# A change to a kernel

A Trainium2 kernel in raw Bass. Each change is traced through the code before it is run; then its result is given, and at the end why.

## The inputs

From the reference program:

~~~python
D_MODEL = 2048
BATCH = 1
SEQ = 256
DEPTH = 1
CHUNK = 64
WINDOW = 128
WINDOW_CHUNKS = WINDOW // CHUNK
ATTN_WIDTH = D_MODEL // 2
ATTN_HEAD_DIM = 64
ATTN_HEADS = ATTN_WIDTH // ATTN_HEAD_DIM
ATTN_KV_HEADS = max(1, ATTN_HEADS // 8)
ATTN_KV_WIDTH = ATTN_KV_HEADS * ATTN_HEAD_DIM
RET_WIDTH = D_MODEL - ATTN_WIDTH
RET_HEADS = 4
RET_HEAD_DIM = RET_WIDTH // RET_HEADS
D_MIX = ATTN_WIDTH + RET_WIDTH
D_FF = ((8 * D_MODEL // 3 + 255) // 256) * 256
ROPE_BASE = 10000.0
EPS = 1e-6
IN_SPLITS = (ATTN_WIDTH, ATTN_KV_WIDTH, ATTN_KV_WIDTH, RET_WIDTH, RET_WIDTH, RET_WIDTH, RET_WIDTH)
D_IN = sum(IN_SPLITS)
kernel_name = 'hybrid_swa_sink_retention_macaron'
_drawn_inputs = setup_inputs
def setup_inputs(seed: int = 0) -> dict:
    key = jax.random.key(seed)
    ks = jax.random.split(key, 16)
    def normal(k, shape, scale):
        return jax.random.normal(k, shape, jnp.float32) * scale
    return {
        'x': normal(ks[0], (BATCH, SEQ, D_MODEL), 1.0),
        'norm_ffn1_w': 1.0 + normal(ks[1], (DEPTH, D_MODEL), 0.02),
        'ffn1_w_gate': normal(ks[2], (DEPTH, D_MODEL, D_FF), D_MODEL ** -0.5),
        'ffn1_w_up': normal(ks[3], (DEPTH, D_MODEL, D_FF), D_MODEL ** -0.5),
        'ffn1_w_down': normal(ks[4], (DEPTH, D_FF, D_MODEL), D_FF ** -0.5),
        'norm_mix_w': 1.0 + normal(ks[5], (DEPTH, D_MODEL), 0.02),
        'w_in': normal(ks[6], (DEPTH, D_MODEL, D_IN), D_MODEL ** -0.5),
        'attn_sinks': normal(ks[7], (DEPTH, ATTN_HEADS), 1.0),
        'ret_gn_w': 1.0 + normal(ks[8], (DEPTH, RET_WIDTH), 0.02),
        'w_out': normal(ks[9], (DEPTH, D_MIX, D_MODEL), D_MIX ** -0.5),
        'norm_ffn2_w': 1.0 + normal(ks[10], (DEPTH, D_MODEL), 0.02),
        'ffn2_w_gate': normal(ks[11], (DEPTH, D_MODEL, D_FF), D_MODEL ** -0.5),
        'ffn2_w_up': normal(ks[12], (DEPTH, D_MODEL, D_FF), D_MODEL ** -0.5),
        'ffn2_w_down': normal(ks[13], (DEPTH, D_FF, D_MODEL), D_FF ** -0.5),
        'norm_final_w': 1.0 + normal(ks[14], (D_MODEL,), 0.02),
    }
def setup_inputs(seed=0):
    import zlib
    import numpy as np
    out = dict(_drawn_inputs(seed))
    spreads = {}
    factors = {'norm_ffn1_w': 5.322,
     'norm_mix_w': 3.399,
     'attn_sinks': 171.817,
     'ret_gn_w': 64.432,
     'norm_ffn2_w': 32.869,
     'norm_final_w': 21.64}
    for name, (base, spread) in spreads.items():
        noise = np.random.default_rng([zlib.crc32(name.encode()), seed]).standard_normal(out[name].shape)
        drawn = base * np.exp(spread * noise) if base else spread * noise
        out[name] = __import__('jax').numpy.asarray(drawn.astype(out[name].dtype))
    for name, factor in factors.items():
        out[name] = (out[name] * factor).astype(out[name].dtype)
    return out
~~~

## The kernel

This version passes the check below. Parts that the changes do not touch are left out, as marked.

~~~python
from contextlib import ExitStack
import numpy as np
import concourse.bass as bass
from concourse import mybir
P = 128
D = 2048
SEQ = 256
T = SEQ // P
KT = D // P
F = 5632
W = 512
NF = F // W
ND = D // W
D_IN = 5376
WI = 448
NI = D_IN // WI
CH = 64
HD = 64
# ... lines 19 to 22 left out
RD = 256
A_K, A_V, R_Q, R_V, R_G = 1024, 1152, 1280, 3328, 4352
EPS = 1e-6
RAW = 4
LEAD = 4
HALF = 2 * W
G_FFN = [0, 3 * NF + NI + 4]
G_IN = 3 * NF
G_OUT = G_IN + NI
HALVES = 8 * (G_FFN[1] + 3 * NF)
X_FFN = [2, 2 + 4 * NF + 8]
X_OUT = 2 + 4 * NF
FFN1, MIX, FFN2, FINAL = range(4)
ALU = mybir.AluOpType
ACT = mybir.ActivationFunctionType
AX = mybir.AxisListType
# ... lines 39 to 41 left out
def build(nc, x_d, norms_d, g1, u1, d1, w_in, sinks_d, gn_d, w_out, g2, u2, d2, fw_d, ident_d, cos_d, sin_d,
          decay_d, out_d):
    ffn_w = [(g1, u1, d1), (g2, u2, d2)]
    with ExitStack() as ctx:
        def sb(name, shape, dt=F32, stack=ctx):
            return stack.enter_context(nc.sbuf_tensor(name, shape, dt))
        def sem(name):
            return ctx.enter_context(nc.semaphore(name))
# ... lines 50 to 53 left out
        w_hi = sb("w_hi", [P, LEAD, 2, W], F32R)
        w_lo = sb("w_lo", [P, LEAD, 2, W], F32R)
        proj = sb("proj", [P, T, D_IN])
        attT_hi = sb("attT_hi", [P, KT // 2, SEQ], F32R)
        attT_lo = sb("attT_lo", [P, KT // 2, SEQ], F32R)
# ... lines 59 to 67 left out
        sq = sb("sq", [P, 4, T, ND])
        ms = sb("ms", [P, 4, T])
        ms_eps = sb("ms_eps", [P, 4, T])
        rstd = sb("rstd", [P, 4, T])
        minus_half = sb("minus_half", [P, T])
        with ExitStack() as ffn:
            sg = sb("sg", [P, T, W], F32, ffn)
            h = sb("h", [P, T, W], F32, ffn)
            hT_hi = sb("hT_hi", [P, 4, SEQ], F32R, ffn)
            hT_lo = sb("hT_lo", [P, 4, SEQ], F32R, ffn)
# ... lines 78 to 88 left out
        neg_m = sb("neg_m", [P, T * QUAD])
        sink_m = sb("sink_m", [P, T * QUAD])
        sink_e = sb("sink_e", [P, T * QUAD])
# ... lines 92 to 97 stand in the diff
        rkT = probs[:].rearrange("p t h c -> p (t h c)")[:, 2 * SEQ:4 * SEQ].rearrange("p (k s) -> p k s", k=2)
# ... lines 99 to 104 stand in the diff
        gn_rstd = sb("gn_rstd", [P, RH, T])
        ps = ctx.enter_context(nc.psum_tensor("ps", [P, 8, W], F32))
        B_GATE, B_UP, B_DOWN = 0, 2, 4
        raw_loaded = [sem(f"raw_loaded{s}") for s in range(RAW)]
        x_loaded = [sem(f"x_loaded{n}") for n in range(ND)]
        consts_loaded = sem("consts_loaded")
        mix_consts = sem("mix_consts")
        fw_loaded = sem("fw_loaded")
        hi_ready = sem("hi_ready")
        lo_ready = sem("lo_ready")
        half_used = sem("half_used")
# ... lines 116 to 118 left out
        sq_ready = sem("sq_ready")
        ms_added = sem("ms_added")
        ms_ready = sem("ms_ready")
        rstd_ready = sem("rstd_ready")
# ... lines 123 to 127 left out
        hT_lo_ready = sem("hT_lo_ready")
        x_added = sem("x_added")
# ... lines 130 to 132 left out
        kT_ready = sem("kT_ready")
# ... lines 134 to 165 left out
        gn_ready = sem("gn_ready")
        y_raw_ready = sem("y_raw_ready")
        y_ready = sem("y_ready")
# ... lines 169 to 175 stand in the diff
            return ap.bitcast(F32)
        def rot_view(half, head):
            qk = proj[:, :, R_Q:R_V].rearrange("p t (q h d) -> p t q h d", q=2, h=RH)
            return qk[:, :, :, head, half * (RD // 2):(half + 1) * (RD // 2)]
        @block.sync
        def _(sp):
            def load(g, s, src, width=W):
                if not (isinstance(g, int) and g == 0):
                    sp.wait_ge(lo_ready, 8 * g + 2 * s - 6)
                dst = raw[:, s, :].rearrange("p (k c) -> p k c", k=4)[:, :, 0:width]
                sp.dma_start(dst, src).then_inc(raw_loaded[s], 16)
            def rows(w, r0, c0, width=W):
                return w[bass.ds(r0, 4 * P), bass.ds(c0, width)].rearrange("(k p) c -> p k c", p=P)
            def load_ffn_in(f, g, i, loaded=0):
                for part in range(2):
                    for s in range(4):
                        if 4 * part + s >= loaded:
                            load(g + part, s, rows(ffn_w[f][part], 4 * P * s, i * W))
            def load_ffn_down(f, g, i):
                for s in range(4):
                    load(g, s, rows(ffn_w[f][2], i * W, s * W))
            def load_ffn(f):
                load_ffn_in(f, G_FFN[f], 0, 2 * (f == 0))
                if f == 0:
                    for t, t_d in ((sinks, sinks_d), (gn_w, gn_d), (cos, cos_d), (sin, sin_d), (decay, decay_d)):
# ... lines 201 to 207 stand in the diff
                    load_ffn_down(f, g + 2, i - 1)
                load_ffn_down(f, G_FFN[f] + 3 * NF - 1, NF - 1)
            xv = x_d.rearrange("(t p) c -> p t c", p=P)
            sp.dma_start(ident[:], ident_d).then_inc(consts_loaded, 16)
            sp.dma_start(norms[:], norms_d).then_inc(consts_loaded, 16)
            for n in range(ND):
                sp.dma_start(x[:, :, n * W:(n + 1) * W], xv[:, :, n * W:(n + 1) * W]).then_inc(x_loaded[n], 16)
# ... lines 215 to 217 left out
            with sp.Fori(0, NI) as b:
                for s in range(4):
                    load(b + G_IN, s, rows(w_in, 4 * P * s, b * WI, WI), WI)
            for part in range(2):
                for n in range(ND):
                    for u in range(2):
                        s = 2 * (n % 2) + u
                        load(G_OUT + 2 * part + n // 2, s, rows(w_out, D // 2 * part + 4 * P * u, n * W))
            load_ffn(1)
# ... lines 227 to 234 stand in the diff
            def half(g, k, a_hi, a_lo, kt, bank, first, last, width=W):
                pe.wait_ge(lo_ready, 8 * g + (k + 1))
                for j in range(2):
                    for t in range(T):
                        out = ps[:, bank + t, 0:width]
                        xh, xl = (a[:, kt + j, t * P:(t + 1) * P] for a in (a_hi, a_lo))
                        wh, wl = (w[:, k % LEAD, j, 0:width] for w in (w_hi, w_lo))
                        pe.matmul(out, xh, wh, start=first and j == 0, stop=False)
                        pe.matmul(out, xh, wl, start=False, stop=False)
                        mm = pe.matmul(out, xl, wh, start=False, stop=last and j == 1)
                mm.then_inc(half_used, 1)
            def turn(bank, col, src):
                return pe.transpose(ps[0:src.shape[1], bank, col:col + P], src, ident[:])
            def turn_x(norm, n):
                if norm == FFN1:
                    pe.wait_ge(x_loaded[n], 16)
                else:
                    pe.wait_ge(x_added, {MIX: X_FFN[0] + 4 * (NF - 1), FFN2: X_OUT + 4}[norm] + n + 1)
                bank = (B_GATE, B_UP, B_DOWN, B_UP)[n]
                if n == 3:
                    pe.wait_ge(xT_lo_ready, 4 * norm + 2)
                elif n == 0 and norm == MIX:
                    pe.wait_ge(silu_done, T * NF)
                elif n == 1 and norm == MIX:
                    pe.wait_ge(h_ready, T * NF)
# ... lines 260 to 265 left out
                for j in range(4):
                    for t in range(T):
                        kt = 4 * n + j
                        mm = turn(bank + j // 2, (j % 2) * SEQ + t * P, x[:, t, kt * P:(kt + 1) * P])
                mm.then_inc(xT_turned, 1)
            def wide(norm, g, bank, width=W, h_of=None):
                for k in range(8):
                    if norm is not None and k % 2 == 0:
                        pe.wait_ge(xT_lo_ready, 4 * norm + k // 2 + 1)
                    half(g, k, xT_hi, xT_lo, 2 * k, bank, k == 0, k == 7, width)
                    if norm is not None and bank == B_GATE and k in (1, 3):
                        turn_x(norm, (k + 3) // 2)
                    if h_of is not None and k == 1:
                        turn_h(*h_of)
            def turn_h(f, i, bank=B_DOWN):
                c = 11 * f + i
                pe.wait_ge(h_ready, 2 * c + 2)
                if bank == B_DOWN:
                    pe.wait_ge(x_added, 4 * i + (X_FFN[f] - 1))
                for b in range(2):
                    for j in range(2):
# ... lines 287 to 319 stand in the diff
                pe.wait_ge(kT_in_ready, quad)
                for t in range(T):
                    for hh in range(QUAD):
                        for c in range(2):
                            n = CH if t == 0 and c == 0 else 2 * CH
                            mm = pe.matmul(ps[c * CH:(c + 1) * CH, B_DOWN + 2 + t, hh * P:hh * P + n],
                                           qT[:, t, hh * P + c * CH:hh * P + (c + 1) * CH],
                                           kT[:, t, c, 0:n], start=True, stop=True)
                mm.then_inc(logits_ready, 1)
            def weigh(quad):
# ... lines 330 to 332 left out
                for t in range(T):
                    for hh in range(QUAD):
                        for c in range(2):
                            col = (t * QUAD + hh) * HD
                            mm = pe.matmul(ps[c * CH:(c + 1) * CH, B_DOWN + 2, col:col + HD],
                                           probsT[:, t, hh * P + c * CH:hh * P + (c + 1) * CH],
                                           v[:, t, c, :], start=True, stop=True)
                mm.then_inc(pv_done, 1)
            def in_projection():
                def pair(i, quad=None):
                    for e in range(2):
                        pe.wait_ge(proj_ready, 2 * i + (e + 1))
                        for k in range(8):
# ... lines 346 to 350 left out
                            if quad is not None and (e, k) == (0, 1):
                                pe.wait_ge(kT_ready, 3)
                                pe.wait_ge(q_in_ready, quad)
                                for t in range(T):
                                    for hh in range(QUAD):
                                        mm = turn(B_DOWN + t, hh * P, q_in[:, t, hh * HD:(hh + 1) * HD])
                                mm.then_inc(q_turned, 1)
                            if quad is not None and (e, k) == (0, 3):
                                logits(quad)
                            if quad is not None and (e, k) == (1, 0):
                                pe.wait_ge(probs_ready, quad)
                                for t in range(T):
                                    for hh in range(QUAD):
                                        mm = turn(B_DOWN + t, hh * P, probs[:, t, hh, :])
                                mm.then_inc(probs_turned, 1)
                            if quad is not None and (e, k) == (1, 2):
                                weigh(quad)
                            if quad is not None and (e, k) == (1, 5):
                                pe.wait_ge(att_ready, quad)
                                for k2 in range(2):
                                    for t in range(T):
                                        mm = turn(B_DOWN + 3, k2 * SEQ + t * P, att[:, t, k2 * P:(k2 + 1) * P])
                                mm.then_inc(att_turned, 1)
                with pe.Fori(0, 2) as i:
                    pair(i)
                pe.wait_ge(proj_ready, 2 + 3)
                for g in range(KV):
# ... lines 378 to 384 stand in the diff
                pe.wait_ge(rot, 6 * (hd + 1))
                pe.wait_ge(proj_ready, 2 + NI)
                if hd:
                    pe.wait_ge(rqT_ready, hd)
                    pe.wait_ge(rkT_ready, hd)
                for qk in range(2):
                    for dt in range(2):
                        for t in range(T):
                            c0 = R_Q + qk * RH * RD + hd * RD + dt * P
                            mm = turn(B_GATE + qk, dt * SEQ + t * P, proj[:, t, c0:c0 + P])
                mm.then_inc(rqk_turned, 1)
            def retention_scores(hd):
# ... lines 397 to 400 left out
                for m in range(T):
                    for dt in range(2):
                        mm = pe.matmul(ps[:, B_UP, 2 * P * m:2 * P * m + SEQ - m * P], rkT[:, dt, m * P:(m + 1) * P],
                                       rqT[:, dt, m * P:SEQ], start=dt == 0, stop=dt == 1)
                mm.then_inc(scores_done, 1)
            def retention_out(hd):
# ... lines 407 to 409 left out
                for t in range(T):
                    for m in range(t + 1):
                        c0 = 2 * P * m + (t - m) * P
                        mm = pe.matmul(ps[:, B_UP + 1, t * RD:(t + 1) * RD], scores[:, c0:c0 + P],
                                       proj[:, m, R_V + hd * RD:R_V + (hd + 1) * RD], start=m == 0, stop=m == t)
                mm.then_inc(ret_done, 1)
            def retention_turn(hd):
                pe.wait_ge(y_ready, hd + 1)
                for k2 in range(2):
                    for t in range(T):
                        mm = turn(B_UP, k2 * SEQ + t * P, y[:, t, k2 * P:(k2 + 1) * P])
                mm.then_inc(y_turned, 1)
            pe.wait_ge(consts_loaded, 32)
            turn_x(FFN1, 0)
# ... lines 424 to 430 stand in the diff
                    if n == 0:
                        pe.wait_ge(attT_lo_ready, 1 + k + 1)
                    if n >= 2 and k == 0:
                        pe.wait_ge(x_added, X_OUT + n - 1)
                    half(G_OUT, q, attT_hi, attT_lo, 2 * k, B_DOWN + 2 * (n % 2), k == 0, k == 3)
                else:
                    if n == 0:
                        pe.wait_ge(retT_lo_ready, k + 1)
                    if k == 0:
# ... lines 440 to 452 stand in the diff
            ffn(1)
        @block.scalar
        def _(act):
            def split(g, k, first=False):
                g, k = g + k // 8, k % 8
                s = k // 2
                if not first:
                    act.wait_ge(half_used, 8 * g + (k + 1 - LEAD))
                if k % 2 == 0:
                    act.wait_ge(raw_loaded[s], 16 * g + 16)
                dst = w_hi[:, k % LEAD, :, :].rearrange("p k c -> p (k c)")
                act.activation(dst, raw[:, s, (k % 2) * HALF:(k % 2 + 1) * HALF], ACT.Copy).then_inc(hi_ready, 1)
            def position(g, k):
                if not (isinstance(g, int) and 8 * g + k + LEAD >= HALVES):
                    split(g, k + LEAD)
            def xT(norm, n):
                act.wait_ge(xT_turned, 4 * norm + n + 1)
                bank = (B_GATE, B_UP, B_DOWN, B_UP)[n]
                for j in range(4):
                    kt = 4 * n + j
# ... lines 473 to 485 stand in the diff
                    act.activation(junk[:, t, :], x[:, t, n * W:(n + 1) * W], ACT.Square,
                                   accum_out=sq[:, norm, t, n:n + 1]).then_inc(sq_ready, 1)
            def silu(f, g, i):
                act.wait_ge(half_used, 8 * g + 8)
                for t in range(T):
                    if not (isinstance(i, int) and f == 0):
# ... lines 492 to 501 stand in the diff
                for k in range(16):
                    position(g0, k)
                    if k in (1, 3):
                        xT((FFN1, FFN2)[f], (k + 3) // 2)
                    if k in (2, 3, 4, 5) and (f == 0 or k > 3):
                        squares((FFN1, FFN2)[f], k - 2)
# ... lines 508 to 514 stand in the diff
                        if k == 1:
# ... lines 516 to 523 stand in the diff
                        if k in (3, 5):
                            xT(MIX, (k - 3) // 2)
                            squares(MIX, (k - 3) // 2)
                        if k == 7:
                            for n in (2, 3):
# ... lines 529 to 535 stand in the diff
                for t in range(T):
                    a = act.activation(proj[:, t, bass.ds(b * WI, WI)], ps[:, bank + t, 0:WI], ACT.Copy,
                                       scale=rstd[:, MIX, t:t + 1])
                a.then_inc(proj_ready, 1)
            def in_pair(i, j=None):
                for k in range(16):
                    position(2 * i + G_IN, k)
                    if k == 7:
                        proj_out(2 * i, B_GATE)
# ... lines 545 to 548 left out
                    if k == 1:
                        act.wait_ge(q_turned, j + 1)
                        act.activation(qT.rearrange("p t c -> p (t c)"),
                                       ps[0:HD, B_DOWN:B_DOWN + 2, :].rearrange("p t c -> p (t c)"),
                                       ACT.Copy).then_inc(qT_ready, 1)
# ... lines 554 to 564 left out
                    if k == 8:
                        act.wait_ge(probs_turned, j + 1)
                        act.activation(probsT[:, 0, :], ps[:, B_DOWN, :], ACT.Copy).then_inc(probsT_a, 1)
                    if k == 13:
                        act.wait_ge(att_turned, j + 1)
                        act.activation(attT_hi[:, bass.ds(2 * j, 2), :], ps[:, B_DOWN + 3, :].rearrange(
                            "p (k s) -> p k s", k=2), ACT.Copy).then_inc(attT_hi_ready, 1)
            act.wait_ge(consts_loaded, 32)
            act.sem_inc(proj_ready, 2)
            for n in range(2):
                xT(FFN1, n)
# ... lines 576 to 578 left out
            act.wait_ge(rstd_ready, MIX + 1)
            with act.Fori(0, 2) as i:
                in_pair(i)
            with act.Fori(0, NQ) as j:
# ... lines 583 to 590 stand in the diff
                    gate = proj[:, :, R_G + hd * RD:R_G + (hd + 1) * RD]
# ... lines 592 to 599 stand in the diff
                        act.wait_ge(y_turned, hd)
# ... lines 601 to 607 stand in the diff
                        a = act.activation(xT_hi[:, 8 + 2 * hd + k2, :], ps[:, B_UP, k2 * SEQ:(k2 + 1) * SEQ],
                                           ACT.Copy, scale=gn_w[:, 2 * hd + k2:2 * hd + k2 + 1])
                    a.then_inc(retT_hi_ready, 1)
                if q in (22, 26):
# ... lines 612 to 617 stand in the diff
                g, k = g + k // 8, k % 8
                dve.wait_ge(hi_ready, 8 * g + (k + 1))
                flat = "p k c -> p (k c)"
                dve.tensor_tensor(w_lo[:, k % LEAD, :, :].rearrange(flat),
                                  raw[:, k // 2, (k % 2) * HALF:(k % 2 + 1) * HALF],
                                  f32(w_hi[:, k % LEAD, :, :].rearrange(flat)), ALU.subtract).then_inc(lo_ready, 1)
            def position(g, k):
                if not (isinstance(g, int) and 8 * g + k + LEAD >= HALVES):
                    split(g, k + LEAD)
            def xT(norm, n):
                dve.wait_ge(xT_hi_ready, 4 * norm + n + 1)
                bank = (B_GATE, B_UP, B_DOWN, B_UP)[n]
                for j in range(4):
                    kt = 4 * n + j
                    a = dve.scalar_tensor_tensor(out=xT_lo[:, kt, :],
                                                 in0=ps[:, bank + j // 2, (j % 2) * SEQ:(j % 2 + 1) * SEQ],
# ... lines 634 to 644 stand in the diff
                for t in range(T):
                    dve.wait_ge(silu_done, 2 * i + (22 * f + t + 1))
                    if not (isinstance(i, int) and f == 0) and t == 0:
                        dve.wait_ge(hT_turned, 2 * i + 22 * f)
# ... lines 649 to 660 stand in the diff
                for t in range(T):
                    xb = x[:, t, n * W:(n + 1) * W]
                    a = dve.scalar_tensor_tensor(out=xb, in0=ps[:, B_DOWN + 2 * (n % 2) + t, :], scalar=scale,
                                                 in1=xb, op0=ALU.mult, op1=ALU.add)
                a.then_inc(x_added, 1)
            def ffn(f):
                g0 = G_FFN[f]
                for k in range(16):
                    position(g0, k)
                    if k in (1, 3):
                        xT((FFN1, FFN2)[f], (k + 3) // 2)
                    if k == 5:
                        mean_square((FFN1, FFN2)[f])
# ... lines 674 to 680 stand in the diff
                        if k == 1:
                            hT(f, i - 1)
                        if k == 15:
# ... lines 684 to 697 stand in the diff
                    if f == 0 and k == 7:
# ... lines 699 to 704 stand in the diff
                    if j is None:
                        continue
                    if k == 3:
                        dve.wait_ge(logits_ready, j + 1)
                        first = ps[0:CH, B_DOWN + 2, :].rearrange("p (h c) -> p h c", h=QUAD)
                        dve.memset(first[:, :, CH:2 * CH], -3.0e38).then_inc(soft, 1)
                        dve.wait_ge(soft, 4 * j + 1)
                        dve.tensor_reduce(lmax[:], ps[:, B_DOWN + 2:B_DOWN + 4, :].rearrange(
                            "p t (h c) -> p (t h) c", h=QUAD), AX.X, ALU.max).then_inc(soft, 1)
# ... lines 714 to 718 left out
                        dve.tensor_tensor(sink_m[:], sinks[:, bass.ds(8 * j, 8)], neg_m[:],
                                          ALU.add).then_inc(sink_m_ready, 1)
                    if k == 8:
                        dve.wait_ge(sink_e_ready, j + 1)
                        dve.tensor_tensor(den2[:], den[:], sink_e[:], ALU.add).then_inc(soft, 1)
# ... lines 724 to 726 left out
                        dve.tensor_copy(probsT[:, 1, :], ps[:, B_DOWN + 1, :]).then_inc(probsT_b, 1)
                    if k == 10:
                        dve.wait_ge(pv_done, j + 1)
                        dve.wait_ge(soft, 4 * j + 4)
                        dve.tensor_tensor(att[:].rearrange("p t (h d) -> p (t h) d", h=QUAD),
                                          ps[:, B_DOWN + 2, :].rearrange("p (h d) -> p h d", d=HD),
                                          rden[:].unsqueeze(2).to_broadcast([P, T * QUAD, HD]),
                                          ALU.mult).then_inc(att_ready, 1)
# ... lines 735 to 740 left out
            dve.sem_inc(x_added, X_FFN[0])
# ... lines 742 to 749 left out
            dve.tensor_scalar(neg_sinks[:], sinks[:], -1.0, None, ALU.mult).then_inc(neg_sinks_ready, 1)
# ... lines 751 to 754 left out
            turned = ps[0:HD, B_DOWN, :].rearrange("p (g t c) -> p g t c", g=KV, t=T)
            dve.tensor_copy(kT_all[:, :, :, 1, :], turned).then_inc(kT_ready, 1)
            dve.tensor_copy(kT_all[:, :, :, 0, 0:CH], turned[:, :, :, 0:CH]).then_inc(kT_ready, 1)
            dve.tensor_copy(kT_all[:, :, 1, 0, CH:2 * CH], turned[:, :, 0, CH:2 * CH]).then_inc(kT_ready, 1)
            dve.wait_ge(neg_sinks_ready, 1)
            with dve.Fori(0, NQ) as j:
                in_pair(j + 2, j)
            for q in range(32):
# ... lines 763 to 777 stand in the diff
                        dve.bn_stats(stats[:, hd, t, :], ps[:, B_UP + 1, t * RD:(t + 1) * RD]).then_inc(stats_done, 1)
                    for t in range(T):
# ... lines 780 to 785 left out
                    for t in range(T):
                        dve.scalar_tensor_tensor(out=y_raw[:, t, :], in0=ps[:, B_UP + 1, t * RD:(t + 1) * RD],
# ... lines 788 to 794 stand in the diff
                        a = dve.scalar_tensor_tensor(
                            out=xT_lo[:, 8 + 2 * hd + k2, :], in0=ps[:, B_UP, k2 * SEQ:(k2 + 1) * SEQ],
                            scalar=gn_w[:, 2 * hd + k2:2 * hd + k2 + 1], in1=f32(xT_hi[:, 8 + 2 * hd + k2, :]),
                            op0=ALU.mult, op1=ALU.subtract)
                    a.then_inc(retT_lo_ready, 1)
# ... lines 800 to 819 stand in the diff
                if again:
                    pool.wait_ge(q_turned, j)
                    pool.wait_ge(v_in_ready, j)
# ... lines 823 to 828 stand in the diff
                if again:
                    pool.wait_ge(pv_done, j)
# ... lines 831 to 833 left out
            def rotate(hd):
                t1, t2 = rot_view(0, hd), rot_view(1, hd)
                c, s = (a[:].unsqueeze(2).to_broadcast([P, T, 2, RD // 2]) for a in (cos, sin))
                step = 6 * hd
                if hd:
                    pool.wait_ge(rot, step)
                pool.tensor_tensor(rot_a, t1, s, ALU.mult).then_inc(rot, 1)
                pool.tensor_tensor(rot_b, t2, s, ALU.mult).then_inc(rot, 1)
                pool.wait_ge(rot, step + 2)
                pool.tensor_tensor(t1, t1, c, ALU.mult).then_inc(rot, 1)
                pool.tensor_tensor(t2, t2, c, ALU.mult).then_inc(rot, 1)
                pool.wait_ge(rot, step + 4)
                pool.tensor_tensor(t1, t1, rot_b, ALU.subtract).then_inc(rot, 1)
                pool.tensor_tensor(t2, t2, rot_a, ALU.add).then_inc(rot, 1)
            def rsqrt_of_head(hd):
                pool.wait_ge(mv_ready, T * (hd + 1))
                pool.tensor_scalar(var_eps[:, hd, :], mv[:, hd, :, 1], EPS, None, ALU.add).then_inc(var_eps_ready, 1)
                pool.wait_ge(var_eps_ready, hd + 1)
                pool.tensor_tensor(gn_rstd[:, hd, :], var_eps[:, hd, :], minus_half[:], ALU.pow).then_inc(gn_ready, 1)
            pool.memset(minus_half[:], -0.5).then_inc(half_const, 1)
            pool.wait_ge(half_const, 1)
            rsqrt_of_norm(FFN1)
            rsqrt_of_norm(MIX)
            pool.wait_ge(rstd_ready, MIX + 1)
# ... lines 858 to 862 left out
            vals = proj[:, :, A_V:R_Q].rearrange("p t (g d) -> p g t d", g=KV)
            pool.tensor_copy(v_all[:, :, :, 1, :], vals).then_inc(v_ready, 1)
            pool.wait_ge(v_ready, 2)
# ... lines 866 to 872 stand in the diff
                stage(j)
            pool.wait_ge(v_in_ready, NQ)
# ... lines 875 to 877 left out
            for hd in range(RH):
                rotate(hd)
# ... lines 880 to 886 stand in the diff
    by_token = [f(ang).astype(np.float32).reshape(T, P, RD // 2).transpose(1, 0, 2) for f in (np.cos, np.sin)]
    log_gamma = np.log(1.0 - 2.0 ** (-5.0 - np.arange(RH, dtype=np.float64)))
# ... lines 889 to 891 left out
    tiles = np.concatenate([full[:, 0:P, :], full[:, P:SEQ, P:SEQ]], axis=2)
    return {"ident": np.eye(P, dtype=np.float32), "cos": by_token[0], "sin": by_token[1],
            "decay": tiles.transpose(1, 0, 2).astype(np.float32)}
# ... lines 895 to 922 left out
~~~

## The check

Each version is built for the chip and then run in the instruction-level simulator with its race detector on. The run must end, and the outputs must be finite and agree with the reference within bounds. A version can fail by a data race, a semaphore race, a deadlock, NaN or inf, wrong values, a read of memory that it has not written, or a refusal by the build. The simulator fills memory that was never written with NaN and refuses most reads of bytes that still belong to an earlier tile. The race detector takes semaphore waits and drains, with what follows from them, as order. Queue order serves between TensorE's matmuls and transposes, except in the row-tile case below; on another engine it does not order a compute instruction's write after an earlier compute instruction's read, whatever the distance. It also counts as data races, when nothing orders them, two engines on one PSUM bank and 32-partition quadrant, reads included; two matmuls from different row tiles of one tiling mode into one bank and quadrant; and two Pool instructions in which different Q7 cores both read or both write the same 16 partitions, the cores being counted from each operand's start partition. A wait on an engine's compute instruction covers its earlier compute instructions. Most reads of SBUF or PSUM bytes last written under another tensor's name are refused, padding included.

## Change 1, to the kernel above

~~~diff
--- before.py
+++ after.py
@@ -92,6 +92,7 @@
         den = sb("den", [P, T * QUAD])
         den2 = sb("den2", [P, T * QUAD])
         rden = sb("rden", [P, T * QUAD])
+        last_hT_hi, last_hT_lo = attT_hi[:, 0:4, :], attT_lo[:, 0:4, :]
         rot_a = q_in[:].rearrange("p t (q c) -> p t q c", q=2)
         rot_b = qT_full[:, 0, :].rearrange("p (t q c) -> p t q c", t=T, q=2)
         rqT = probs[:].rearrange("p t h c -> p (t h c)")[:, 0:2 * SEQ].rearrange("p (k s) -> p k s", k=2)
@@ -99,6 +100,8 @@
         scores = probsT[:, 0, 0:3 * P]
         y_raw = probsT[:, 1, :].rearrange("p (t c) -> p t c", t=T)
         y = att
+        final_w = proj[:, 0, 0:D]
+        normed = proj[:, :, D:2 * D]
         stats = sb("stats", [P, RH, T, 6])
         mv = sb("mv", [P, RH, T, 2])
         var_eps = sb("var_eps", [P, RH, T])
@@ -169,7 +172,10 @@
         y_turned = sem("y_turned")
         retT_hi_ready = sem("retT_hi_ready")
         retT_lo_ready = sem("retT_lo_ready")
-        out_ready = sem("out_ready")
+        last_done = sem("last_done")
+        x_final = sem("x_final")
+        x_weighted = sem("x_weighted")
+        out_ready = [sem(f"out_ready{t}") for t in range(T)]
         stored = sem("stored")
         block = ctx.enter_context(nc.Block())
         def f32(ap):
@@ -201,7 +207,7 @@
                         sp.dma_start(t[:], t_d).then_inc(mix_consts, 16)
                 else:
                     sp.wait_ge(retT_lo_ready, RH)
-                    sp.dma_start(proj[:, 0, 0:D], fw_d.partition_broadcast(P)).then_inc(fw_loaded, 16)
+                    sp.dma_start(final_w, fw_d.partition_broadcast(P)).then_inc(fw_loaded, 16)
                 with sp.Fori(1, NF) as i:
                     g = 3 * i + (G_FFN[f] - 1)
                     load_ffn_in(f, g, i)
@@ -227,8 +233,8 @@
             ov = out_d.rearrange("(t p) c -> p t c", p=P)
             for t in range(T):
                 for n in range(ND):
-                    sp.wait_ge(out_ready, ND * t + n + 1)
-                    sp.dma_start(ov[:, t, n * W:(n + 1) * W], x[:, t, n * W:(n + 1) * W]).then_inc(stored, 16)
+                    sp.wait_ge(out_ready[t], n + 1)
+                    sp.dma_start(ov[:, t, n * W:(n + 1) * W], normed[:, t, n * W:(n + 1) * W]).then_inc(stored, 16)
             sp.wait_ge(stored, 16 * T * ND)
         @block.tensor
         def _(pe):
@@ -287,33 +293,54 @@
                         for t in range(T):
                             mm = turn(bank + b, j * SEQ + t * P, h[:, t, (2 * b + j) * P:(2 * b + j + 1) * P])
                     mm.then_inc(hT_turned, 1)
-            def down(f, g, i, tail=False):
-                c = 11 * f + i
+            def down(f, g, i, last=False):
+                pe.wait_ge(hT_lo_ready, 2 * (11 * f + i) + 2)
                 for n in range(ND):
                     if n > 0:
                         pe.wait_ge(x_added, 4 * i + (X_FFN[f] + n - 1))
                     for u in range(2):
-                        if n == 0:
-                            pe.wait_ge(hT_lo_ready, 2 * c + (u + 1 if tail else 2))
                         half(g, 2 * n + u, hT_hi, hT_lo, 2 * u, B_DOWN + 2 * (n % 2), u == 0, u == 1)
-                    if tail and f == 0 and n in (1, 2):
+                    if last and n == 1:
+                        turn_h(f, NF - 1, B_GATE)
+            def last_down(f, g):
+                i = NF - 1
+                pe.wait_ge(hT_lo_ready, 2 * (11 * f + i) + 2)
+                for n in range(ND):
+                    pe.wait_ge(x_added, 4 * i + (X_FFN[f] + n - 1))
+                    bank = B_DOWN + 2 * (n % 2)
+                    if f == 1 and n == ND - 1:
+                        pe.wait_ge(lo_ready, HALVES)
+                        for t in range(T):
+                            for kt in range(4):
+                                wh, wl = (w[:, (6 + kt // 2) % LEAD, kt % 2, :] for w in (w_hi, w_lo))
+                                xh, xl = (a[:, kt, t * P:(t + 1) * P] for a in (last_hT_hi, last_hT_lo))
+                                pe.matmul(ps[:, bank + t, :], xh, wh, start=kt == 0, stop=False)
+                                pe.matmul(ps[:, bank + t, :], xh, wl, start=False, stop=False)
+                                mm = pe.matmul(ps[:, bank + t, :], xl, wh, start=False, stop=kt == 3)
+                            mm.then_inc(last_done, 1)
+                        break
+                    for u in range(2):
+                        half(g, 2 * n + u, last_hT_hi, last_hT_lo, 2 * u, bank, u == 0, u == 1)
+                    if f == 0 and n in (1, 2):
                         turn_x(MIX, n - 1)
-                if tail and f == 0:
+                if f == 0:
                     turn_x(MIX, 2)
                     turn_x(MIX, 3)
             def ffn(f):
                 norm = (FFN1, FFN2)[f]
                 wide(norm, G_FFN[f], B_GATE)
                 wide(norm, G_FFN[f] + 1, B_UP)
-                with pe.Fori(1, NF) as i:
+                def step(i, last=False):
                     g = 3 * i + (G_FFN[f] - 1)
                     pe.wait_ge(silu_done, 2 * i + 22 * f)
                     wide(None, g, B_GATE, h_of=(f, i - 1))
                     pe.wait_ge(h_ready, 2 * i + 22 * f)
                     wide(None, g + 1, B_UP)
-                    down(f, g + 2, i - 1)
-                turn_h(f, NF - 1, B_GATE)
-                down(f, G_FFN[f] + 3 * NF - 1, NF - 1, tail=True)
+                    down(f, g + 2, i - 1, last)
+                with pe.Fori(1, NF - 1) as i:
+                    step(i)
+                step(NF - 1, last=True)
+                last_down(f, G_FFN[f] + 3 * NF - 1)
             def logits(quad):
                 pe.wait_ge(kT_ready, 3)
                 pe.wait_ge(qT_ready, quad)
@@ -378,7 +405,6 @@
                     for t in range(T):
                         mm = turn(B_DOWN, (g * T + t) * P, proj[:, t, A_K + g * HD:A_K + (g + 1) * HD])
                 mm.then_inc(k_turned, 1)
-                pe.wait_ge(kT_ready, 3)
                 with pe.Fori(1, NQ + 1) as quad:
                     pair(quad + 1, quad)
             def retention_start(hd):
@@ -424,7 +450,6 @@
             turn_x(FFN1, 1)
             ffn(0)
             in_projection()
-            retention_start(0)
             for q in range(32):
                 n, k = q // 4 % ND, q % 4
                 if q < 16:
@@ -440,13 +465,13 @@
                         pe.wait_ge(x_added, X_OUT + 4 + n - 1)
                     half(G_OUT, q, xT_hi, xT_lo, 8 + 2 * k, B_DOWN + 2 * (n % 2), k == 0, k == 3)
                 if q < 16:
-                    if k == 1:
+                    if k == 0:
+                        retention_start(n)
+                    if k == 2:
                         retention_scores(n)
-                    if k == 2:
+                    if k == 3:
                         retention_out(n)
-                    if k == 3 and n < 3:
-                        retention_start(n + 1)
-                if q % 4 == 0 and 4 <= q <= 16:
+                if q % 4 == 1 and 5 <= q <= 17:
                     retention_turn(q // 4 - 1)
                 if q in (22, 26):
                     turn_x(FFN2, (q - 22) // 4)
@@ -473,13 +498,15 @@
                     a = act.activation(xT_hi[:, kt, :], ps[:, bank + j // 2, (j % 2) * SEQ:(j % 2 + 1) * SEQ],
                                        ACT.Copy, scale=norms[:, norm, kt:kt + 1])
                 a.then_inc(xT_hi_ready, 1)
-            def squares(norm, n):
-                if norm == FFN1:
+            def squares(norm, n, tiles=range(T)):
+                if norm == FINAL and n == ND - 1:
+                    act.wait_ge(x_final, tiles[0] + 1)
+                elif norm == FFN1:
                     act.wait_ge(x_loaded[n], 16)
                 else:
                     act.wait_ge(x_added, {MIX: X_FFN[0] + 4 * (NF - 1), FFN2: X_OUT + 4,
                                           FINAL: X_FFN[1] + 4 * (NF - 1)}[norm] + n + 1)
-                for t in range(T):
+                for t in tiles:
                     c = T * (4 * norm + n) + t
                     if c >= T:
                         act.wait_ge(sq_ready, c - T + 1)
@@ -492,10 +519,10 @@
                         act.wait_ge(h_ready, 2 * i + (22 * f + t - 1))
                     act.activation(sg[:, t, :], ps[:, B_GATE + t, :], ACT.Silu,
                                    scale=rstd[:, (FFN1, FFN2)[f], t:t + 1]).then_inc(silu_done, 1)
-            def hT(f, i, bank=B_DOWN):
+            def hT(f, i, dst=hT_hi, bank=B_DOWN):
                 for b in range(2):
                     act.wait_ge(hT_turned, 2 * i + (22 * f + b + 1))
-                    act.activation(hT_hi[:, 2 * b:2 * b + 2, :].rearrange("p k s -> p (k s)"), ps[:, bank + b, :],
+                    act.activation(dst[:, 2 * b:2 * b + 2, :].rearrange("p k s -> p (k s)"), ps[:, bank + b, :],
                                    ACT.Copy).then_inc(hT_hi_ready, 1)
             def ffn(f):
                 g0 = G_FFN[f]
@@ -508,7 +535,7 @@
                     if k == 7:
                         act.wait_ge(rstd_ready, (FFN1, FFN2)[f] + 1)
                         silu(f, g0, 0)
-                with act.Fori(1, NF) as i:
+                def step(i, last=False):
                     g = 3 * i + (g0 - 1)
                     for k in range(24):
                         position(g, k)
@@ -516,8 +543,12 @@
                             hT(f, i - 1)
                         if k == 7:
                             silu(f, g, i)
+                        if last and k == 19:
+                            hT(f, i, last_hT_hi, B_GATE)
+                with act.Fori(1, NF - 1) as i:
+                    step(i)
+                step(NF - 1, last=True)
                 g = g0 + 3 * NF - 1
-                hT(f, NF - 1, B_GATE)
                 for k in range(8):
                     position(g, k)
                     if f == 0:
@@ -529,7 +560,7 @@
                                 xT(MIX, n)
                             for n in (2, 3):
                                 squares(MIX, n)
-                    elif k % 2:
+                    elif k in (1, 3, 5):
                         squares(FINAL, k // 2)
             def proj_out(b, bank):
                 act.wait_ge(half_used, 8 * b + (8 * G_IN + 8))
@@ -583,8 +614,8 @@
                 in_pair(j + 2, j)
             for q in range(32):
                 position(G_OUT, q)
-                if q == 0 or q in (3, 7, 11):
-                    hd = (q + 1) // 4
+                if q % 4 == 0 and q < 16:
+                    hd = q // 4
                     act.wait_ge(rqk_turned, hd + 1)
                     act.activation(rqT.rearrange("p k s -> p (k s)"), ps[:, B_GATE, :],
                                    ACT.Copy).then_inc(rqT_ready, 1)
@@ -592,8 +623,8 @@
                     if hd == 0:
                         act.wait_ge(proj_ready, 2 + NI)
                     act.activation(gate, gate, ACT.Silu).then_inc(gate_ready, 1)
-                if q % 4 == 3 and q < 16:
-                    hd = q // 4
+                if q % 4 == 0 and 4 <= q <= 16:
+                    hd = q // 4 - 1
                     act.wait_ge(gn_ready, hd + 1)
                     act.wait_ge(y_raw_ready, T * (hd + 1))
                     if hd:
@@ -601,7 +632,7 @@
                     for t in range(T):
                         a = act.activation(y[:, t, :], y_raw[:, t, :], ACT.Copy, scale=gn_rstd[:, hd, t:t + 1])
                     a.then_inc(y_ready, 1)
-                if q % 4 == 0 and 4 <= q <= 16:
+                if q % 4 == 1 and 5 <= q <= 17:
                     hd = q // 4 - 1
                     act.wait_ge(y_turned, hd + 1)
                     for k2 in range(2):
@@ -612,6 +643,16 @@
                     xT(FFN2, (q - 22) // 4)
                     squares(FFN2, (q - 22) // 4)
             ffn(1)
+            def scale_first(n):
+                yb = normed[:, 0, n * W:(n + 1) * W]
+                act.activation(yb, yb, ACT.Copy, scale=rstd[:, FINAL, 0:1]).then_inc(out_ready[0], 1)
+            squares(FINAL, ND - 1, (0,))
+            act.wait_ge(rstd_ready, FINAL + 1)
+            act.wait_ge(x_weighted, 2 * (ND - 1) + 1)
+            scale_first(0)
+            squares(FINAL, ND - 1, (1,))
+            for n in range(1, ND):
+                scale_first(n)
         @block.vector
         def _(dve):
             def split(g, k):
@@ -634,11 +675,11 @@
                                                  scalar=norms[:, norm, kt:kt + 1], in1=f32(xT_hi[:, kt, :]),
                                                  op0=ALU.mult, op1=ALU.subtract)
                 a.then_inc(xT_lo_ready, 1)
-            def mean_square(norm):
-                dve.wait_ge(sq_ready, T * (4 * norm + 4))
-                dve.tensor_reduce(ms[:, norm, :], sq[:, norm, :, :], AX.X, ALU.add).then_inc(ms_added, 1)
-                dve.wait_ge(ms_added, norm + 1)
-                dve.tensor_scalar(ms_eps[:, norm, :], ms[:, norm, :], 1.0 / D, EPS, ALU.mult,
+            def mean_square(norm, t0=0, t1=T):
+                dve.wait_ge(sq_ready, T * (4 * norm + 3) + t1)
+                dve.tensor_reduce(ms[:, norm, t0:t1], sq[:, norm, t0:t1, :], AX.X, ALU.add).then_inc(ms_added, 1)
+                dve.wait_ge(ms_added, norm + t0 + 1)
+                dve.tensor_scalar(ms_eps[:, norm, t0:t1], ms[:, norm, t0:t1], 1.0 / D, EPS, ALU.mult,
                                   ALU.add).then_inc(ms_ready, 1)
             def gated(f, g, i):
                 dve.wait_ge(half_used, 8 * g + 16)
@@ -649,12 +690,11 @@
                     dve.scalar_tensor_tensor(out=h[:, t, :], in0=ps[:, B_UP + t, :],
                                              scalar=rstd[:, (FFN1, FFN2)[f], t:t + 1], in1=sg[:, t, :],
                                              op0=ALU.mult, op1=ALU.mult).then_inc(h_ready, 1)
-            def hT(f, i, bank=B_DOWN):
+            def hT(f, i, hi=hT_hi, lo=hT_lo, bank=B_DOWN):
                 for b in range(2):
                     dve.wait_ge(hT_hi_ready, 2 * i + (22 * f + b + 1))
-                    dve.tensor_tensor(hT_lo[:, 2 * b:2 * b + 2, :].rearrange("p k s -> p (k s)"),
-                                      ps[:, bank + b, :],
-                                      f32(hT_hi[:, 2 * b:2 * b + 2, :].rearrange("p k s -> p (k s)")),
+                    dve.tensor_tensor(lo[:, 2 * b:2 * b + 2, :].rearrange("p k s -> p (k s)"), ps[:, bank + b, :],
+                                      f32(hi[:, 2 * b:2 * b + 2, :].rearrange("p k s -> p (k s)")),
                                       ALU.subtract).then_inc(hT_lo_ready, 1)
             def add(g, k, n, scale):
                 dve.wait_ge(half_used, 8 * g + (k + 1))
@@ -674,7 +714,7 @@
                     if k == 15:
                         dve.wait_ge(rstd_ready, (FFN1, FFN2)[f] + 1)
                         gated(f, g0, 0)
-                with dve.Fori(1, NF) as i:
+                def step(i, last=False):
                     g = 3 * i + (g0 - 1)
                     for k in range(24):
                         position(g, k)
@@ -684,14 +724,23 @@
                             gated(f, g, i)
                         if k >= 16 and k % 2:
                             add(g, k, (k - 16) // 2, 0.5)
+                        if last and k == 19:
+                            hT(f, i, last_hT_hi, last_hT_lo, B_GATE)
+                with dve.Fori(1, NF - 1) as i:
+                    step(i)
+                step(NF - 1, last=True)
                 g = g0 + 3 * NF - 1
-                hT(f, NF - 1, B_GATE)
+                if f == 1:
+                    dve.wait_ge(fw_loaded, 16)
                 for k in range(8):
                     if k < 7:
                         position(g, k)
-                    if k % 2:
+                    if k % 2 and (f == 0 or k < 7):
                         add(g, k, k // 2, 0.5)
-                    if k == 7:
+                    if f == 1 and k in (1, 3, 5):
+                        for t in range(T):
+                            weigh_final(t, k // 2)
+                    if f == 0 and k == 7:
                         position(g, k)
                     if f == 0 and k in (3, 5):
                         xT(MIX, (k - 3) // 2)
@@ -699,6 +748,12 @@
                         xT(MIX, 2)
                         xT(MIX, 3)
                         mean_square(MIX)
+            def weigh_final(t, n):
+                cols = slice(n * W, (n + 1) * W)
+                if t == 0 and n < ND - 1:
+                    dve.wait_ge(x_added, X_FFN[1] + 4 * (NF - 1) + n + 1)
+                dve.tensor_tensor(normed[:, t, cols], x[:, t, cols], final_w[:, cols],
+                                  ALU.mult).then_inc(x_weighted, 1)
             def in_pair(i, j=None):
                 for k in range(16):
                     position(2 * i + G_IN, k)
@@ -763,15 +818,15 @@
                 position(G_OUT, q)
                 if q % 4 == 3:
                     add(G_OUT, q, q // 4 % ND, 1.0)
-                if q == 0 or q in (3, 7, 11):
-                    hd = (q + 1) // 4
+                if q % 4 == 0 and q < 16:
+                    hd = q // 4
                     dve.wait_ge(rqk_turned, hd + 1)
                     dve.tensor_copy(rkT.rearrange("p k s -> p (k s)"), ps[:, B_GATE + 1, :]).then_inc(rkT_ready, 1)
-                if q % 4 == 1 and q < 16:
+                if q % 4 == 2 and q < 16:
                     hd = q // 4
                     dve.wait_ge(scores_done, hd + 1)
                     dve.tensor_tensor(scores, ps[:, B_UP, 0:3 * P], decay[:, hd, :], ALU.mult).then_inc(scores_ready, 1)
-                if q % 4 == 2 and q < 16:
+                if q % 4 == 3 and q < 16:
                     hd = q // 4
                     dve.wait_ge(ret_done, hd + 1)
                     for t in range(T):
@@ -788,7 +843,7 @@
                                                  scalar=mv[:, hd, t, 0:1],
                                                  in1=proj[:, t, R_G + hd * RD:R_G + (hd + 1) * RD],
                                                  op0=ALU.subtract, op1=ALU.mult).then_inc(y_raw_ready, 1)
-                if q % 4 == 0 and 4 <= q <= 16:
+                if q % 4 == 1 and 5 <= q <= 17:
                     hd = q // 4 - 1
                     dve.wait_ge(retT_hi_ready, hd + 1)
                     for k2 in range(2):
@@ -800,20 +855,24 @@
                 if q in (22, 26):
                     xT(FFN2, (q - 22) // 4)
             ffn(1)
-            mean_square(FINAL)
-            dve.wait_ge(rstd_ready, FINAL + 1)
-            dve.wait_ge(fw_loaded, 16)
             for t in range(T):
-                for n in range(ND):
-                    xb = x[:, t, n * W:(n + 1) * W]
-                    dve.scalar_tensor_tensor(out=xb, in0=xb, scalar=rstd[:, FINAL, t:t + 1],
-                                             in1=proj[:, 0, n * W:(n + 1) * W], op0=ALU.mult,
-                                             op1=ALU.mult).then_inc(out_ready, 1)
+                dve.wait_ge(last_done, t + 1)
+                xb = x[:, t, (ND - 1) * W:]
+                dve.scalar_tensor_tensor(out=xb, in0=ps[:, B_DOWN + 2 + t, :], scalar=0.5, in1=xb, op0=ALU.mult,
+                                         op1=ALU.add).then_inc(x_final, 1)
+                dve.wait_ge(x_final, t + 1)
+                weigh_final(t, ND - 1)
+                mean_square(FINAL, t, t + 1)
+            dve.wait_ge(rstd_ready, FINAL + T)
+            dve.wait_ge(x_weighted, T * ND)
+            for n in range(ND):
+                yb = normed[:, 1, n * W:(n + 1) * W]
+                dve.tensor_scalar(yb, yb, rstd[:, FINAL, 1:2], None, ALU.mult).then_inc(out_ready[1], 1)
         @block.gpsimd
         def _(pool):
-            def rsqrt_of_norm(norm):
-                pool.wait_ge(ms_ready, norm + 1)
-                pool.tensor_tensor(rstd[:, norm, :], ms_eps[:, norm, :], minus_half[:],
+            def rsqrt_of_norm(norm, t0=0, t1=T):
+                pool.wait_ge(ms_ready, norm + t0 + 1)
+                pool.tensor_tensor(rstd[:, norm, t0:t1], ms_eps[:, norm, t0:t1], minus_half[:, t0:t1],
                                    ALU.pow).then_inc(rstd_ready, 1)
             def stage(j):
                 again = not isinstance(j, int)
@@ -823,6 +882,8 @@
                 pool.tensor_copy(q_in[:], proj[:, :, bass.ds(j * QUAD * HD, QUAD * HD)]).then_inc(q_in_ready, 1)
                 if again:
                     pool.wait_ge(logits_ready, j)
+                else:
+                    pool.wait_ge(kT_ready, 3)
                 pool.wait_ge(q_in_ready, j + 1)
                 pool.tensor_copy(kT[:], kT_all[:, bass.ds(j // 2, 1), :, :, :].rearrange(
                     "p g t v c -> p (g t) v c")).then_inc(kT_in_ready, 1)
@@ -866,7 +927,6 @@
             pool.tensor_copy(v_all[0:CH, :, :, 0, :], vals[0:CH]).then_inc(v_ready, 1)
             pool.wait_ge(v_ready, 3)
             pool.tensor_copy(v_all[CH:P, :, 1, 0, :], vals[CH:P, :, 0, :]).then_inc(v_ready, 1)
-            pool.wait_ge(kT_ready, 3)
             pool.wait_ge(v_ready, 4)
             stage(0)
             with pool.Fori(1, NQ) as j:
@@ -880,7 +940,8 @@
             for hd in range(RH):
                 rsqrt_of_head(hd)
             rsqrt_of_norm(FFN2)
-            rsqrt_of_norm(FINAL)
+            for t in range(T):
+                rsqrt_of_norm(FINAL, t, t + 1)
 def constants():
     inv = np.float32(10000.0) ** (-np.arange(0, RD, 2, dtype=np.float32) / np.float32(RD))
     ang = np.arange(SEQ, dtype=np.float32)[:, None] * inv.astype(np.float32)[None, :]
~~~

### Trace

1. Hunks in order.
- `last_hT_hi/lo`: names for `attT_hi/lo[:, 0:4, :]`.
- `final_w` = `proj[:,0,0:2048]`; `normed` = `proj[:,:,2048:4096]`.
- Semaphores: `last_done`, `x_final`, `x_weighted`, `out_ready[t]`.
- SP: the weight DMA goes to `final_w`; stores read `normed` and wait per tile.
- PE: `down` with `last`, new `last_down`, the FFN trip 10 unrolled; one `kT_ready` wait dropped; retention pieces one q later.
- ACT: `squares` per tile, `hT` destination, unrolled step, retention shift, `scale_first`.
- DVE: `mean_square` per tile, `hT` operands, unrolled step, `weigh_final`, retention shift, new tail.
- Pool: `rsqrt_of_norm` per tile; `kT_ready` wait moved into `stage`.

2. Unrolled trip, i=10 as a Python int. `silu` has `if not (isinstance(i, int) and f == 0):` before its `h_ready` wait. That guard was meant for i=0, and now also skips the wait at f=0, i=10. Can `sg` be overwritten while `gated` of i=9 reads it? `silu` first waits `half_used` 8g+8. In the gate `wide` of that g, PE runs `turn_h(0, 9)` after k=1, which waits `h_ready` 2·9+2=20, so both tiles of `gated(9)` are done. Halves 2 to 7 of g come after on PE, so `half_used` 8g+8 carries `h_ready` 20. Ordered by what follows from the waits.

3. The same guard in `gated` skips `hT_turned` 20 at f=0, i=10. The hazard is writing `h` while PE transposes it for i=9. `gated` waits `half_used` 8g+16, reached after the up halves, which PE issues after `turn_h(0,9)`. The Trainium skill says PE matmuls complete in program order. Closed. For f=1 both waits are present: `h_ready` 41+t (42 after i=9), `hT_turned` 42.

4. Early last transpose. In `down(..., 9, last)` after n=1, `turn_h(f, 10, B_GATE)` waits `h_ready` 22f+22, so `silu(10)` has left banks 0 and 1. ACT at k=19 does `split(g,23)`, needing `half_used` 8(g+2)+4, which is exactly n=1 finished; then it waits `hT_turned` 22f+21 and 22f+22. DVE at k=19 does its split, `add` n=1, then waits `hT_hi_ready`. PE needs nothing from either of these to reach `turn_h`, so no cycle. ACT then reads bank b after its own increment, and DVE after ACT; PE next writes banks 0,1 in `turn_x(MIX, 0)`, after `hT_lo_ready` 22. For f=1 no further write to them comes.

5. `last_hT` shares `attT`. At f=0 it is written before read under that tensor's name. In the mix, `attT_hi` is rewritten only after `att_turned`, issued by PE after `last_down(0)`; the DVE writer of `attT_lo` is in lines left out. At f=1 the write follows `hT_turned`, after all q<16 halves on PE. Each `hT` writes k-columns 2b to 2b+1, so all four are filled before `hT_lo_ready` reaches 22f+22.

6. `last_down` banks. n=0 waits `x_added` X+39 (bank 4,5 read by n=2 of trip 9), n=1 X+40, n=2 X+41, n=3 X+42. Each is the reader of the same bank pair two adds earlier. For f=0, `turn_x(MIX,0)` after n=1 waits X+41, add of n=0. `turn_x(MIX,2)` into banks 4,5 waits X+43, the n=2 add that read them. Correct.

7. f=1, n=3. Weights of halves 6, 7 sit in slots 2, 3: `(6 + kt // 2) % LEAD`, j=`kt % 2`. Half 2n+u holds kt=2u, 2u+1, matching. `lo_ready` HALVES is reached: `position(g,3)` splits half 7, needing `half_used` 8g+4 (n=1). k≥4 returns at once since 8g+8=HALVES. Nobody waits for the two missing `half_used` increments: DVE `add` at k=7 is skipped for f=1. Each tile is its own group, `start` at kt=0 in bank 6+t, and DVE reads bank 6 while PE writes bank 7. Different banks.

8. Squares and counts. ACT k=1,3,5 runs `squares(FINAL,0..2)`, waiting on adds DVE does at the same k, after splits ACT already fed. `sq_ready` then stands at 30. Tail: t=0 gives 31, t=1 gives 32; `mean_square(FINAL,t,t+1)` waits T·15+t1 = 31, 32. Other norms give T(4n+3)+2, unchanged. `ms_added`, `ms_ready` and `rstd_ready` go 4, 5 for the two tiles; ACT waits `rstd_ready` 4, DVE 5.

9. Tail cycle? DVE t=0: `last_done` 1, `x_final` 1, weigh (7th `x_weighted`), waits 31. ACT waits `x_final` 1, squares, waits `rstd_ready` 4 (Pool, from `ms_ready` 4) and `x_weighted` 2·3+1=7. The seventh increment is t=0, n=3, as six came in ffn(1). ACT then scales one block and squares t=1 after `x_final` 2. DVE's wait for 32 is met by that. No cycle. DVE waits `x_weighted` 8 before scaling tile 1 in place. `out_ready[0]` has only ACT as incrementer, `out_ready[1]` only DVE.

10. `normed` bytes. They cover q/k/v columns of retention, last read by PE in `retention_start(3)`; DVE has waited `ret_done` 4 long before. The gate columns start at 4352, past 4096. `final_w` columns 0 to 2047 of t=0 do not meet `normed`; DVE waits `fw_loaded` 16 before the first weigh. The reads of x are covered by the `x_added` wait at t=0 and by `x_final` for n=3; the final add of x n=3 follows `last_done`, behind PE's X+42 wait, which covers trip 9's write.

11. Retention shift. Old PE order: start(n+1), turn(n), scores(n+1), out(n+1) at 4n+3..4n+6. New: the same order at 4n+4..4n+7. ACT and DVE shift equally; only the out-projection `add` now precedes stats at q%4=3. It waits `half_used` of q=3, issued before `retention_out`, so it cannot block. At q=4 ACT: `rqk_turned` 2, then y(0) from DVE's q=3 statistics; PE turn(0) at q=5. Last: y(3) at q=16, turn(3) at 17, `retT_lo` 4 from DVE q=17; PE needs it at q=19 (k=3). DVE's split at 17 needs ACT position 17, which needs half 17, before turn(3). Closes. Waits of `retention_scores` and `retention_out` at their heads are left out, but their relative order did not move. `y_raw(1)` over y(0)'s read: `ret_done` 2 follows turn(0), which waited `y_ready` 1.

12. `kT_ready`. PE's next write to B_DOWN is the q turn, which keeps `pe.wait_ge(kT_ready, 3)`. Pool's `stage(0)` copies `q_in` first, then waits `kT_ready` 3 before reading `kT_all`; DVE's three increments do not depend on `q_in`. The Pool copy to `v_all[CH:P]`, whose cores count from partition 64, stays ahead of `pool.wait_ge(v_ready, 4)`, which still stands before `stage(0)`. The new `q_in` write lands where other buffers may have lived, yet it reads columns that PE, ACT produced after ffn(0), as the earlier `v_all` copies do.

13. Operand legality: `tensor_reduce` on [P,1,4] to [P,1], `tensor_scalar` with a [P,1] scalar, Pool `pow` on [P,1] in SBUF, these all in fp32. No problem found.

14. Riskiest was the int guard at i=10 in f=0, closed by `turn_h`'s `h_ready` wait ahead of `half_used` 8g+8. No fault remains; the forecast is a pass, the remaining doubt lying in lines left out.

Verdict before the run: it passes the check (chance of passing: 87 in 100).

### Result

The version passed the check.

## Why change 1 passed

A near version failed with a data race:

~~~text
RaceCondition: Single-core race (core 0)
READ(x) without proper synchronization with prior op WRITE(x) which is DVE instruction #1067, but this READ is only synchronized with DVE instructions through #1062.
Prior Instruction I-6082 : DVE TensorScalarPtr wait:S[half_used]>=652 out=[dt.float32@x_set+512:[[4096, 128], [1, 512]]] in=[dt.float32@ps_set+3072:[[4096, 128], [1, 512]], 0.5, dt.float32@x_set+512:[[4096, 128], [1, 512]]] op0=AluOpType.mult reverse0=False op1=AluOpType.add reverse1=False apply_transpose=False is_tensor_scalar_addr=False is_scalar_tensor_tensor=True is_tensor_tensor_scan=False negate_second_output=False 
[cut]
~~~

From that version to this one:

~~~diff
--- before.py
+++ after.py
@@ -751,6 +751,6 @@
             def weigh_final(t, n):
                 cols = slice(n * W, (n + 1) * W)
-                if (t, n) == (0, 0):
-                    dve.wait_ge(x_added, X_FFN[1] + 4 * (NF - 1) + 1)
+                if t == 0 and n < ND - 1:
+                    dve.wait_ge(x_added, X_FFN[1] + 4 * (NF - 1) + n + 1)
                 dve.tensor_tensor(normed[:, t, cols], x[:, t, cols], final_w[:, cols],
                                   ALU.mult).then_inc(x_weighted, 1)
~~~

The place most easily broken is the read of `x` in `weigh_final`, which follows the DVE `add` that writes the same columns. Both sit on one engine. By the check's rule only semaphore waits and drains, with what follows from them, give order there. The VectorE skill page also says that the pipeline drain does not make a same-engine read-after-write safe.

The line that keeps it right is `dve.wait_ge(x_added, X_FFN[1] + 4 * (NF - 1) + n + 1)` under `if t == 0 and n < ND - 1`. With X_FFN[1] = 54 it waits for 95, 96 and 97. `add` increments after both tiles, so the wait at t=0 also covers t=1. For n=3, `dve.wait_ge(x_final, t + 1)` stands before the call.

The near version waited only at `(t, n) == (0, 0)`. Its message names a write at `x_set+512`, so t=0, n=1, under `half_used` >= 652 = 8·81 + 4, and bank 6 (`ps_set+3072`). That is `add(g, 3, 1, 0.5)`, tile 0. The reader is not printed; it is likely `weigh_final(0, 1)`. The last covered instruction, #1062, is likely tile 1 of the n=0 add: two weighs and two splits lie between it and #1067.

The effect of that missing wait on a chip was not run.

The trace in hindsight. Step 10 decided it, in one clause: "covered by the `x_added` wait at t=0 and by `x_final` for n=3". That is the line in which the near version differs. Step 14 ranked the integer guard at i=10 higher; its order through `h_ready` 20 also holds.

Recounted: `HALVES` 656, `sq_ready` 31 and 32, `x_weighted` 7 and 8, `rstd_ready` 4 and 5.

Steps 5, 11 and 12 lean on left-out lines: the writer of `attT_lo`, the waits at the heads of `retention_scores` and `retention_out`, and the memory under `q_in`. The result settles these for the simulator only.

To carry over. When a change adds a DVE read of a tensor that an earlier DVE `add` updates block by block, check that every block's read, not just the first, comes after a wait or an explicit drain from which the completion of that block's own `add` follows.
